# A change to a kernel

A Trainium2 kernel in raw Bass. Each change is traced through the code before it is run; then its result is given, and at the end why.

## The inputs

From the reference program:

~~~python
D_MODEL = 1024
BATCH = 1
SEQ = 1024
DEPTH = 1
MIX_W = D_MODEL
M_HEADS = 4
M_HEAD_DIM = MIX_W // (2 * M_HEADS)
M_W = M_HEADS * M_HEAD_DIM
M_CHUNK = 128
CONV_K = 5
N_GATE = 4 * M_HEADS
A_HEADS = 4
A_V_DIM = (MIX_W - M_W) // A_HEADS
A_NOPE = A_V_DIM
A_ROPE = A_NOPE // 2
A_W = A_HEADS * A_V_DIM
Q_LORA = 3 * D_MODEL // 8
KV_LORA = D_MODEL // 4
ROPE_BASE = 10000.0
Q_BLOCK = 128
N_GROUPS = 4
EXP_PER_GROUP = 8
N_EXPERTS = N_GROUPS * EXP_PER_GROUP
TOP_K = 2
D_EXPERT = D_MODEL // 2
MOE_BLOCK = 128
POS_OFFSET_MAX = 1024
LN_EPS = 1e-5
RMS_EPS = 1e-6
IN_SIZES = (M_W, M_W, M_W, M_W, N_GATE, Q_LORA, KV_LORA, A_ROPE)
N_IN = 4 * M_W + N_GATE + Q_LORA + KV_LORA + A_ROPE
kernel_name = 'hymba_mlstm_mla_hmoe_deepnorm_encoder'
_drawn_inputs = setup_inputs
def setup_inputs(seed: int = 0) -> dict:
    key = jax.random.key(seed)
    ks = iter(jax.random.split(key, 48))
    f32 = jnp.float32
    L, D = DEPTH, D_MODEL
    beta = (8.0 * DEPTH) ** -0.25
    def nrm(shape, scale):
        return scale * jax.random.normal(next(ks), shape, f32)
    x = nrm((BATCH, SEQ, D), 1.0)
    c = nrm((BATCH, D), 1.0)
    positions = (jnp.arange(SEQ, dtype=jnp.int32)[None, :]
                 + jax.random.randint(next(ks), (BATCH, 1), 0, POS_OFFSET_MAX, dtype=jnp.int32))
    fb = jnp.linspace(3.0, 6.0, M_HEADS, dtype=f32)
    zb = jnp.zeros((M_HEADS,), f32)
    gate_base = jnp.stack([zb, fb, zb, fb])
    return {
        'x': x,
        'c': c,
        'positions': positions,
        'w_ada': nrm((L, D, 6 * D), 0.5 * D ** -0.5),
        'b_ada': nrm((L, 6 * D), 0.02),
        'w_in': nrm((L, D, N_IN), D ** -0.5),
        'conv_w': nrm((L, CONV_K, 2 * M_W), CONV_K ** -0.5),
        'conv_b': nrm((L, 2 * M_W), 0.02),
        'gate_b': gate_base[None] + nrm((L, 4, M_HEADS), 0.1),
        'mh_norm_g': 1.0 + nrm((L, M_W), 0.02),
        'q_norm_g': 1.0 + nrm((L, Q_LORA), 0.02),
        'kv_norm_g': 1.0 + nrm((L, KV_LORA), 0.02),
        'w_uq': nrm((L, Q_LORA, A_HEADS * (A_NOPE + A_ROPE)), Q_LORA ** -0.5),
        'w_ukv': nrm((L, KV_LORA, A_HEADS * (A_NOPE + A_V_DIM)), KV_LORA ** -0.5),
        'attn_norm_g': 1.0 + nrm((L, A_W), 0.02),
        'w_out': nrm((L, MIX_W, D), beta * MIX_W ** -0.5),
        'ln1_g': 1.0 + nrm((L, D), 0.02),
        'ln1_b': nrm((L, D), 0.02),
        'w_rg': nrm((L, D, N_GROUPS), D ** -0.5),
        'b_rg': nrm((L, N_GROUPS), 0.01),
        'w_re': nrm((L, D, N_EXPERTS), D ** -0.5),
        'b_re': nrm((L, N_EXPERTS), 0.01),
        'w_gate': nrm((L, N_EXPERTS, D, D_EXPERT), D ** -0.5),
        'w_up': nrm((L, N_EXPERTS, D, D_EXPERT), D ** -0.5),
        'w_down': nrm((L, N_EXPERTS, D_EXPERT, D), beta * D_EXPERT ** -0.5),
        'ln2_g': 1.0 + nrm((L, D), 0.02),
        'ln2_b': nrm((L, D), 0.02),
    }
def setup_inputs(seed=0):
    import zlib
    import numpy as np
    out = dict(_drawn_inputs(seed))
    spreads = {}
    factors = {'conv_b': 8.0,
     'mh_norm_g': 22.0,
     'q_norm_g': 8.0,
     'kv_norm_g': 4.097,
     'attn_norm_g': 14.253,
     'b_rg': 8.0,
     'b_re': 5.828,
     'ln2_g': 7.73,
     'ln2_b': 7.83}
    for name, (base, spread) in spreads.items():
        noise = np.random.default_rng([zlib.crc32(name.encode()), seed]).standard_normal(out[name].shape)
        drawn = base * np.exp(spread * noise) if base else spread * noise
        out[name] = jnp.asarray(drawn.astype(out[name].dtype))
    for name, factor in factors.items():
        out[name] = (out[name] * factor).astype(out[name].dtype)
    return out
~~~

## The kernel

This version passes the check below. Parts that the changes do not touch are left out, as marked.

~~~python
from contextlib import ExitStack, contextmanager
import numpy as np
import concourse.bass as bass
from concourse import mybir
F32 = mybir.dt.float32
I32 = mybir.dt.int32
ALU = mybir.AluOpType
ACT = mybir.ActivationFunctionType
AX = mybir.AxisListType.X
P = 128
D = 1024
T = 1024
TT = T // P
KD = D // P
# ... lines 15 to 19 left out
FE = 512
KF = FE // P
# ... lines 22 to 27 left out
EARLY = 2 * D // 512
GATED = 4
LATE = 4 * D // 512 - GATED
OOB = 4096
LC = 32
LB = NB * P
# ... lines 34 to 39 stand in the diff
C_IM99 = C_SEL + H * P
C_INV = C_IM99 + 32
C_IOTA = C_INV + 32
C_PCOL = C_IOTA + P
C_END = C_PCOL + 1
def constants():
# ... lines 46 to 56 left out
    c[::32, C_SUM:C_SUM + P] = 1
# ... lines 58 to 66 left out
        self.eng, self.sem, self.n, self.off = eng, sem, 0, 0
# ... lines 68 to 87 left out
class Kernel:
    def __init__(self, nc, ins, out):
        self.nc, self.i, self.out = nc, ins, out
        self.ctx = ExitStack()
        self.live = []
        self.scratch_dram()
    def sb(self, name, shape, dt=F32, ctx=None):
        return (ctx or self.ctx).enter_context(self.nc.sbuf_tensor(name, shape, dt))
    def sem(self, name):
        self.live.append(self.nc.alloc_semaphore(name=name))
        return self.live[-1]
# ... lines 99 to 102 left out
    def scratch_dram(self):
        d = lambda n, s, dt=F32: self.nc.dram_tensor(n, s, dt, kind="Internal").ap()
        self.u2d = d("u2_rows", (T, D))
        self.x1d = d("x1_rows", (T, D))
        self.ybuf = d("expert_rows", (2 * T, D))
        self.md = d("m_rows_by_head", (2, H, T))
        self.ad, self.bd = d("a_rows_by_head", (2 * H * T,)), d("log_f_sums", (2 * TT * H,))
    def build(self):
        nc = self.nc
        with self.ctx:
            self.ps = self.ctx.enter_context(nc.psum_tensor("ps", [P, 8, 512], F32))
            self.cst = self.sb("cst", [P, C_END])
# ... lines 115 to 120 stand in the diff
                self.tab = self.sb("sin_cos", [P, 2, TT, 32], ctx=mix)
                self.lat_g = self.sb("lat_g", [P, QL // P + KVL // P], ctx=mix)
                self.kr2 = self.sb("kr_rotated", [P, TT, 2, RO], ctx=mix)
                self.hm = self.sb("mlstm_rows", [P, TT, H * HD], ctx=mix)
                self.lat_in = self.sb("lat_in", [P, TT * (QL + KVL + RO)], ctx=mix)
                by_tile = lambda at, n: self.lat_in[:, TT * at:TT * (at + n)].rearrange("p (t n) -> p t n", t=TT)
                self.cq, self.ckv, self.kr = by_tile(0, QL), by_tile(QL, KVL), by_tile(QL + KVL, RO)
                self.gt = self.sb("gates", [P, TT, 16], ctx=mix)
                self.uT = self.sb("uT", [P, KD, T], ctx=mix)
# ... lines 130 to 136 stand in the diff
                        self.project_tokens()
                    self.qkT = self.sb("qkT", [P, 8, T], ctx=up)
                    self.project_channels(up)
                    self.mlstm(up)
# ... lines 141 to 148 left out
            self.g2, self.b2 = self.sb("ln2_g", [P, D]), self.sb("ln2_b", [P, D])
            self.experts()
    def c(self, at, n=P, parts=P):
        return self.cst[0:parts, at:at + n]
    def project_tokens(self):
        nc, ps, cst, mod = self.nc, self.ps, self.cst, self.mod
# ... lines 155 to 165 left out
        w_ada = self.i["w_ada"].rearrange("(p k) n -> p k n", k=KD)
# ... lines 167 to 170 left out
        ca, wt = self.ca, self.wt
        cols = [(0, 512), (512, 512), (1024, 400), (1424, 320)]
        with ExitStack() as x, nc.Block() as block:
            cc = self.sb("c_cols", [P, KD], ctx=x)
            brow = self.sb("b_ada_rows", [32, P], ctx=x)
            part = mod[:, 4, :].rearrange("p (j n) -> p j n", j=2)
            modc = self.sb("mod_cols", [P, 2, KD], ctx=x)
            xs = self.sb("x_tiles", [P, 2, D], ctx=x)
            xn = self.sb("x_normed_tiles", [P, 2, D], ctx=x)
# ... lines 180 to 186 left out
            def _(sp):
                sp.dma_start(cc[:], self.i["c"].rearrange("(p k) -> p k", k=KD)).then_inc(s_c, 16)
                sp.dma_start(xs[:, 0], x_t[0]).then_inc(s_x[0], 16)
                for n in range(EARLY):
                    sp.dma_start(w[n], w_ada[:, :, n * 512:n * 512 + 512]).then_inc(s_w[n], 16)
# ... lines 192 to 205 left out
            def _(dve):
# ... lines 207 to 221 left out
                def modulated(t):
                    dve.wait_ge(s_tr, t + 1)
                    for k in range(4, KD):
                        op = nc.vector.tensor_scalar(self.uT[:, k, t * P:(t + 1) * P], ps[:, 1, (k - 4) * P:(k - 3) * P],
                                                     modc[:, SC, k:k + 1], modc[:, SH, k:k + 1], ALU.mult, ALU.add)
                    op.then_inc(s_ud, 1)
# ... lines 228 to 242 left out
                modulated(0)
                for t in range(TT):
# ... lines 245 to 247 left out
                    if t + 1 < TT:
                        modulated(t + 1)
                    narrow(t)
            @block.scalar
            def _(act):
                with nc.allow_non_contiguous_dma("one column of ones"):
                    act.dma_start(cst[:, C_ID:C_ID + P], self.i["consts"][:, C_ID:C_ID + P]).then_inc(s_const, 16)
                    act.dma_start(cst[:, C_SUM:C_SUM + 1], self.i["consts"][:, C_SUM:C_SUM + 1]).then_inc(s_const, 16)
                act.dma_start(brow[:], self.i["b_ada"][0:32 * P].rearrange("(a n) -> a n", n=P)).then_inc(s_brow, 16)
                act.wait_ge(s_c, 16)
                nc.scalar.activation(ca[:], cc[:], ACT.Silu).then_inc(s_cact, 1)
                def partial(n):
# ... lines 260 to 262 left out
                    nc.scalar.copy(part[:, n % 2], ps[:, 2 + n % 2, :]).then_inc(s_part, 1)
# ... lines 264 to 266 left out
                def modulated(t):
                    act.wait_ge(s_tr, t + 1)
                    for k in range(4):
                        op = nc.scalar.activation(self.uT[:, k, t * P:(t + 1) * P], ps[:, 0, k * P:(k + 1) * P], ACT.Identity,
                                                  bias=modc[:, SH, k:k + 1], scale=modc[:, SC, k:k + 1])
                    op.then_inc(s_ua, 1)
# ... lines 273 to 275 left out
                def latents(t):
                    act.wait_ge(s_g[3], t + 1)
                    nc.scalar.copy(self.ckv[:, t, :], ps[:, 5, 0:256])
                    nc.scalar.copy(self.kr[:, t, :], ps[:, 5, 256:320]).then_inc(s_e[3], 1)
# ... lines 280 to 282 left out
                for c0, c1 in ((C_ID + P, C_SUM), (C_SUM + 1, C_END)):
                    act.dma_start(cst[:, c0:c1], self.i["consts"][:, c0:c1]).then_inc(s_rest, 16)
                act.wait_ge(s_mod, 1)
                modulated(0)
# ... lines 287 to 351 left out
    def project_channels(self, up):
        nc, ps = self.nc, self.ps
# ... lines 354 to 379 left out
        w_ada = self.i["w_ada"].rearrange("(p k) n -> p k n", k=KD)
        with ExitStack() as x, nc.Block() as block:
# ... lines 382 to 394 left out
            rows = self.sb("a_rows", [H, 2, T], ctx=x)
# ... lines 396 to 411 left out
            def _(sp):
# ... lines 413 to 431 left out
                sp.dma_start(rows[:], self.ad.rearrange("(d h x) -> h d x", d=2, h=H)).then_inc(s_rows, 16)
# ... lines 433 to 439 left out
                sp.dma_start(self.md.rearrange("d h t -> h d t"), rows[:]).then_inc(s_mst, 16)
# ... lines 441 to 444 left out
                for d in range(2):
                    at = d * (TT - 1) * P
                    sp.dma_start(self.mb0[:, d], self.md[d][:, at:at + P].partition_broadcast(P)).then_inc(self.s_mb[d][0], 16)
                sp.dma_start(self.w_late0, w_ada[:, :, EARLY * 512:EARLY * 512 + PC]).then_inc(self.s_lw[0], 16)
            @block.gpsimd
            def _(pool):
                nc.gpsimd.memset(step[:], 0.0).then_inc(s_zero, 1)
                pool.wait_ge(s_mg, 16)
                nc.gpsimd.tensor_tensor(self.hm[:], self.hm[:], mg.unsqueeze(1).to_broadcast([P, TT, H * HD]), ALU.mult).then_inc(s_gm, 1)
                pool.wait_ge(s_gm, 1)
            @block.tensor
            def _(pe):
                m_ = nc.tensor
# ... lines 458 to 478 left out
                m_.transpose(ps[0:64, 5, 0:P], ahc[:].rearrange("p d h c -> p (d h c)"), self.c(C_ID)).then_inc(s_at, 1)
# ... lines 480 to 482 left out
                m_.transpose(ps[:, 6, 0:64], mT[:], self.cst[0:64, C_ID:C_ID + 64]).then_inc(s_mc, 1)
# ... lines 484 to 490 left out
            def _(act):
# ... lines 492 to 503 left out
                for c in range(7):
# ... lines 505 to 508 left out
                    a.copy(raw[:, j, 2:T + 2], ps[:, 2 * j:2 * j + 2, :].rearrange("p a b -> p (a b)")).then_inc(s_raw[j], 1)
# ... lines 510 to 513 left out
                a.copy(raw[:, 1, 2:T // 2 + 2], ps[:, 2, :]).then_inc(s_lraw, 1)
# ... lines 515 to 520 left out
                a.copy(raw[:, 1, T // 2 + 2:T + 2], ps[:, 3, :]).then_inc(s_lraw, 1)
# ... lines 522 to 525 left out
            def _(dve):
# ... lines 527 to 532 left out
                for y in (1, 0):
                    for d in range(2):
                        ch.link(v.tensor_tensor(g2[:, y, d], gt5[:, y, d], gb5[:, y, d].unsqueeze(1).to_broadcast([P, TT, H]), ALU.add))
# ... lines 536 to 539 left out
                ch.link(v.tensor_tensor(ang, pf[:].unsqueeze(2).to_broadcast([P, TT, 32]),
                                        self.c(C_INV, 32).unsqueeze(1).to_broadcast([P, TT, 32]), ALU.mult))
# ... lines 542 to 581 left out
                def convolved_last():
                    dve.wait_ge(s_act[1], 3)
                    for n, (t0, t1) in enumerate(SPLIT):
                        dve.wait_ge(s_lraw, n + 1)
                        part = acc[:, 1, t0:t1]
                        ch.link(v.tensor_scalar(part, raw[:, 1, t0:t1], cw[:, 7, 0:1], cw[:, 7, 5:6], ALU.mult, ALU.add))
                        for tap in range(1, 5):
                            op = v.scalar_tensor_tensor(out=part, in0=raw[:, 1, t0 + tap:t1 + tap], scalar=cw[:, 7, tap:tap + 1], in1=part,
# ... lines 590 to 603 left out
                def maxima():
                    dve.wait_ge(s_rows, 48)
                    st = step[:].rearrange("h d c t -> h d (c t)")
                    v.tensor_tensor_scan(rows[:, 0, :], st[:, 0, :], rows[:, 0, :], 0.0, ALU.add, ALU.max).then_inc(s_M, 1)
                    v.tensor_tensor_scan(rows[:, 1, :][:, ::-1], st[:, 1, :][:, ::-1], rows[:, 1, :][:, ::-1], 0.0, ALU.add, ALU.max).then_inc(s_M, 1)
# ... lines 609 to 638 left out
    def mlstm(self, up):
        nc, ps = self.nc, self.ps
# ... lines 641 to 645 left out
        s_lb = [self.sem(f"b_ada_late_loaded{r}") for r in range(4)]
        s_lp, s_lpc, s_ls, s_late = (self.sem(n) for n in ("late_partial", "late_partial_copied", "late_spread", "late_ready"))
        w_ada = self.i["w_ada"].rearrange("(p k) n -> p k n", k=KD)
# ... lines 649 to 651 left out
        with ExitStack() as x, nc.Block() as block:
# ... lines 653 to 658 left out
            w_late = [self.w_late0, sb("w_ada_late", [P, KD, PC])[:]]
            part = sb("late_partial", [P, PC])
            late_rows = [self.mod[:, 2, :], self.mod[:, 3, :], self.mod[:, 4, :], self.gate2[:]]
            late = lambda n: late_rows[n // 4][:, n % 4 * PC:(n % 4 + 1) * PC]
            HALVES = [(i, d) for i in range(TT) for d in range(2)]
# ... lines 664 to 666 left out
            def _(sp):
                def modulation(n):
                    if n > 1:
                        sp.wait_ge(s_lp, n - 1)
                    at = EARLY * 512 + n * PC
                    sp.dma_start(w_late[n % 2], w_ada[:, :, at:at + PC]).then_inc(s_lw[n % 2], 16)
# ... lines 673 to 677 left out
                def bias(r):
                    at = EARLY * 512 + r * D
                    sp.dma_start(late_rows[r], self.i["b_ada"][at:at + D].partition_broadcast(P)).then_inc(s_lb[r], 16)
                maxima(*HALVES[2])
                maxima(*HALVES[3])
                bias(0)
                modulation(1)
# ... lines 685 to 691 stand in the diff
                        bias(k // 4 + 1)
# ... lines 693 to 699 stand in the diff
                a = nc.scalar
                def decays(i, d):
# ... lines 702 to 724 left out
                keys(0, 1)
                decays(1, 0)
# ... lines 727 to 736 stand in the diff
            def _(pe):
                t = nc.tensor
# ... lines 739 to 781 left out
                def partial(n):
# ... lines 783 to 785 left out
                    for k in range(KD):
                        j = 32 * (k % 4)
                        m = t.matmul(ps[j:j + 32, 7, 0:PC], self.ca[:, k:k + 1].to_broadcast([P, 32]), w_late[n % 2][:, k, :], start=k < 4, stop=k >= 4)
                    m.then_inc(s_lp, 1)
                def spread(n):
                    pe.wait_ge(s_lpc, n + 1)
                    t.matmul(ps[:, 7, PC:2 * PC], self.c(C_SUM), part[:], start=True, stop=True).then_inc(s_ls, 1)
                scores(0, 0)
                key_turns(0, 0)
                scores(0, 1)
                partial(0)
                key_turns(0, 1)
# ... lines 798 to 810 stand in the diff
                ch = Chain(dve, s_v)
                po = ps[:, 3:5, 0:2 * hn].rearrange("p b (h e) -> p b h e", h=2)
                def masked(i, d):
# ... lines 814 to 816 left out
                    v.tensor_tensor(w[:, d], mb[i % 2][:, d], self.c((C_MFW, C_MBW)[d]).unsqueeze(1).to_broadcast([P, H, P]), ALU.add).then_inc(S["mm"][d], 1)
# ... lines 818 to 827 left out
                def rows(i, d):
# ... lines 829 to 835 left out
                    v.tensor_tensor(self.hdir[:, d, c:c + 1, :].rearrange("p a (b h e) -> p (a b) h e", b=2, h=2),
                                    po[:, :, :, 0:HD], den4.to_broadcast([P, 2, 2, HD]), ALU.mult).then_inc(S["h"][d], 1)
# ... lines 838 to 847 left out
                def modulated(k):
                    if k % 4 == 0:
                        dve.wait_ge(s_lb[k // 4], 16)
                    dve.wait_ge(s_ls, k + 1)
                    v.scalar_tensor_tensor(out=late(k), in0=ps[:, 7, PC:2 * PC], scalar=0.0 if k // 4 == 1 else 1.0, in1=late(k),
                                           op0=ALU.add, op1=ALU.add).then_inc(s_late, 1)
                masked(0, 0)
                masked(0, 1)
                v.memset(cst8[:], 0.0).then_inc(s_c0, 1)
                dve.wait_ge(s_c0, 1)
                weighted(0, 0)
# ... lines 859 to 865 stand in the diff
                    rows(i, d)
# ... lines 867 to 873 stand in the diff
            self.attend()
    def latent_projections(self, at):
        nc, ps = self.nc, self.ps
# ... lines 877 to 880 left out
        self.qnT = self.sb("qnT", [P, TT + 1, H, P], ctx=at)
        self.qrT = self.sb("qrT", [P, TT + 1, 2, P], ctx=at)
        self.knT = self.sb("knT", [P, H, T], ctx=at)
        self.krT = self.sb("krT", [P, T], ctx=at)
        self.va = self.sb("va", [P, TT, H * HD], ctx=at)
        s_cen, s_sq, s_var, s_std = (self.sem(n) for n in ("mln_centred", "mln_squared", "mln_var", "mln_std"))
        NL = QL // P + KVL // P
        with ExitStack() as x, nc.Block() as block:
# ... lines 889 to 894 left out
            bc = lambda ap: ap.unsqueeze(2).to_broadcast([P, H, HD])
# ... lines 896 to 908 left out
            def _(dve):
# ... lines 910 to 913 left out
                def norm(t):
                    dve.wait_ge(s_tr, t + 1)
                    ch.link(v.tensor_tensor(tn[:, 0:QL].unsqueeze(1), self.cq[:, bass.ds(t, 1), :],
                                            self.rlat[:, 0, bass.ds(t, 1)].unsqueeze(2).to_broadcast([P, 1, QL]), ALU.mult))
                    v.tensor_tensor(tn[:, QL:QL + KVL].unsqueeze(1), self.ckv[:, bass.ds(t, 1), :],
                                    self.rlat[:, 1, bass.ds(t, 1)].unsqueeze(2).to_broadcast([P, 1, KVL]), ALU.mult).then_inc(s_n, 1)
                def rotate(t):
# ... lines 921 to 926 left out
                    sn = self.tab[:, 0, bass.ds(t, 1), :].to_broadcast([P, H, 32])
                    cs = self.tab[:, 1, bass.ds(t, 1), :].to_broadcast([P, H, 32])
# ... lines 929 to 962 left out
            def _(act):
# ... lines 964 to 966 left out
                def key_tile(t):
                    act.wait_ge(s_tr, t + 1)
                    a.copy(tn[:, QL + KVL:].rearrange("p (a b c) -> p a b c", a=1, b=2), self.kr2[:, bass.ds(t, 1)]).then_inc(s_kr, 1)
                def turned(t, j):
# ... lines 971 to 974 left out
                    a.copy(self.krT[:, bass.ds(t * P, P)], ps[:, NL // 4, (NL % 4) * P:(NL % 4 + 1) * P]).then_inc(s_tre, 1)
                def copies(t):
                    act.wait_ge(s_qn, t + 1)
                    a.copy(self.qnT[:, bass.ds(t, 1)], ps[:, 2, :].rearrange("p (a h t) -> p a h t", a=1, h=H)).then_inc(s_qne, 1)
                    act.wait_ge(s_va, t + 1)
                    a.copy(self.va[:, bass.ds(t, 1), :], ps[:, 5, :].rearrange("p (a n) -> p a n", a=1)).then_inc(s_vae, 1)
                    act.wait_ge(s_qrt, t + 2)
                    a.copy(self.qrT[:, bass.ds(t, 1)], ps[:, 6, 0:2 * P].rearrange("p (a b t) -> p a b t", a=1, b=2)).then_inc(s_qrte, 1)
# ... lines 983 to 1005 left out
            def _(pe):
                m_ = nc.tensor
# ... lines 1008 to 1011 left out
                def turn(t):
# ... lines 1013 to 1015 left out
                    for j in range(NL + 1):
                        m = m_.transpose(ps[:, j // 4, (j % 4) * P:(j % 4 + 1) * P], tn[:, j * P:(j + 1) * P], ident)
                    m.then_inc(s_tr, 1)
                def products1(t, j):
# ... lines 1020 to 1022 left out
                    for h in range(H):
                        for k in range(KVL // P):
                            m = m_.matmul(ps[:, 3, h * P:(h + 1) * P], wkv[:, k, h * 256:h * 256 + P], cT[:, j, nq + k, :],
# ... lines 1026 to 1056 left out
    def attend(self):
        nc, ps = self.nc, self.ps
        s_q, s_S, s_nm, s_p, s_t, s_td, s_ta, s_o, s_oe, s_v = (self.sem(n) for n in (
            "q_tile", "pair_scores", "neg_max", "probs", "probs_turned", "pT_dve", "pT_act", "attn_out", "attn_copied", "att_dve"))
        with ExitStack() as x, nc.Block() as block:
# ... lines 1062 to 1073 left out
            def _(pe):
                m_ = nc.tensor
# ... lines 1076 to 1114 left out
            def _(act):
                a = nc.scalar
                a.copy(qs[:], self.qnT[:, 0])
                a.copy(qrs[:], self.qrT[:, 0]).then_inc(s_q, 1)
# ... lines 1119 to 1122 left out
                def turned(n, j):
                    act.wait_ge(s_t, n + 1)
                    if j == 0:
                        a.copy(pT[:, 0, 4:8, :], ps[:, 5, :].rearrange("p (k t) -> p k t", k=4)).then_inc(s_ta, 1)
                    else:
                        a.copy(pT[:, 1].rearrange("p k t -> p (k t)"), ps[:, 4:6, :].rearrange("p a b -> p (a b)")).then_inc(s_ta, 1)
                with act.Fori(0, TT) as t:
                    for g in range(2):
# ... lines 1131 to 1134 left out
                        if g == 0:
                            act.wait_ge(s_S, t * 2 + 2)
                            a.copy(qs[:], self.qnT[:, bass.ds(t + 1, 1)].rearrange("p a h t -> p (a h) t"))
                            a.copy(qrs[:], self.qrT[:, bass.ds(t + 1, 1)].rearrange("p a h t -> p (a h) t")).then_inc(s_q, 1)
# ... lines 1139 to 1172 left out
    def output_projection(self):
        nc, ps, mod = self.nc, self.ps, self.mod
# ... lines 1175 to 1182 left out
        with ExitStack() as x, nc.Block() as block:
# ... lines 1184 to 1221 left out
            def _(act):
# ... lines 1223 to 1227 left out
                def turned(t):
                    for half in range(2):
# ... lines 1230 to 1232 left out
                        a.copy(hT[:, t % 2, 4 * half:4 * half + 4, :].rearrange("p k t -> p (k t)"), ps[:, half, :]).then_inc(s_hT, 1)
# ... lines 1234 to 1239 left out
                def u2_turned(t):
                    for half in range(2):
# ... lines 1242 to 1244 left out
                        a.copy(uT[:, 4 * half:4 * half + 4].rearrange("p k t -> p (k t)"), ps[:, 4 + half, :]).then_inc(s_uT, 1)
                def logits(t):
                    act.wait_ge(s_l, t + 1)
                    a.copy(self.lg[:, t, :], ps[:, 6, 0:NG + E]).then_inc(s_le, 1)
# ... lines 1249 to 1269 left out
            def _(pe):
                m_ = nc.tensor
                ident = self.c(C_ID)
                def turn(t):
                    for half, rows in enumerate((self.hm, self.oa)):
# ... lines 1275 to 1278 left out
                        for k in range(4):
                            m = m_.transpose(ps[:, half, k * P:(k + 1) * P], rows[:, t, k * P:(k + 1) * P], ident)
                        m.then_inc(s_ht, 1)
                def products(t, half):
                    if t > 0:
                        pe.wait_ge(s_ye, 2 * (t - 1) + half + 1)
                    for k in range(KD):
                        if half == 0 and k % 4 == 0:
                            pe.wait_ge(s_hT, 2 * t + k // 4 + 1)
                        m = m_.matmul(ps[:, 2 + half, :], hT[:, t % 2, k, :], wo[:, k, half * 512:half * 512 + 512], start=k == 0, stop=k == KD - 1)
                    m.then_inc(s_y, 1)
                def u2_turn(t):
                    for half in range(2):
# ... lines 1292 to 1294 left out
                        for k in range(4 * half, 4 * half + 4):
                            m = m_.transpose(ps[:, 4 + half, (k % 4) * P:(k % 4 + 1) * P], u2[:, t % 2, k * P:(k + 1) * P], ident)
                        m.then_inc(s_ut, 1)
                def logits(t):
# ... lines 1299 to 1302 left out
                    for k in range(KD):
                        if k % 4 == 0:
                            pe.wait_ge(s_uT, 2 * t + k // 4 + 1)
                        m = m_.matmul(ps[:, 6, 0:NG + E], uT[:, k, :], wr[:, k, :], start=k == 0, stop=k == KD - 1)
# ... lines 1307 to 1372 left out
    def experts(self):
        nc, ps, ctx = self.nc, self.ps, self.ctx
        s_v, s_d, s_e, s_d2, s_e2, s_A, s_rank, s_cols, s_rows, s_tbl = (self.sem(n) for n in (
            "rt_dve", "g_shifted", "g_exp", "e_gap", "e_exp", "assigned", "ranked", "table_columns", "table_rows", "block_table_ready"))
        s_ids, s_hot, s_map, s_asg, s_lasg, s_first = (self.sem(n) for n in (
# ... lines 1378 to 1380 left out
        s_x0, s_xg, s_xt, s_xT, s_G, s_U, s_sg, s_h, s_ht, s_hT, s_Y, s_yd, s_out = (self.sem(n) for n in (
            "slots_cleared", "slots_gathered", "x_turned", "xT_copied", "gate_product", "up_product", "gate_silu", "h_ready", "hid_turned", "hidT_ready",
            "down_product", "y_gated", "y_scattered"))
# ... lines 1384 to 1389 stand in the diff
        wd_d = self.i["w_down"].rearrange("e (k p) f -> e p k f", p=P)
        yq = self.ybuf.rearrange("r (q d) -> (r q) d", q=4)
        Q = D // 4
# ... lines 1393 to 1399 left out
        with ExitStack() as x, nc.Block() as block:
            sb = lambda n, s, dt=F32: self.sb(n, s, dt, ctx=x)
            wg, wu = sb("w_gate_sb", [P, 2, KD, FE]), sb("w_up_sb", [P, 2, KD, FE])
            wd = sb("w_down_sb", [P, 2, KF, D])
            lwg, lwu, lwd = sb("light_gate_sb", [P, KD, FE]), sb("light_up_sb", [P, KD, FE]), sb("light_down_sb", [P, KF, D])
            xg = sb("x_slots", [P, D])
# ... lines 1406 to 1408 left out
            ys = sb("y_slots", [P, D])
            xl = sb("light_x", [LC, D])
# ... lines 1411 to 1424 left out
            at_col = [buf[:, 0:TT * NCOL].rearrange("p (t c) -> p t c", t=TT) for buf in (sg, h)]
# ... lines 1426 to 1445 left out
            z = wd[:].rearrange("p a k d -> p (a k) d")
            pairs = [buf.rearrange("p (t k d) -> p t k d", k=2, d=D) for buf in (
# ... lines 1448 to 1464 stand in the diff
                    le = entry(sp, 6, b, E - 1)
                    sp.wait_ge(s_lG, b + 1)
                    sp.wait_ge(s_xt, b + 1)
                    sp.dma_start(lwg[:], wg_d[bass.ds(le, 1)].rearrange("a p k f -> p (a k) f")).then_inc(s_lgu, 16)
                    sp.dma_start(lwu[:], wu_d[bass.ds(le, 1)].rearrange("a p k f -> p (a k) f")).then_inc(s_lgu, 16)
                    sp.wait_ge(s_lY, b + 1)
                    sp.dma_start(lwd[:], wd_d[bass.ds(le, 1)].rearrange("a p k f -> p (a k) f")).then_inc(s_ld, 16)
                    new = entry(sp, 3, b, 1)
                    with sp.If(new > 0):
# ... lines 1474 to 1476 left out
                        for j, (src, dst) in enumerate(((wg_d, wg), (wu_d, wu), (wd_d, wd))):
                            sp.wait_ge(s_w[j], landed)
                            sp.wait_ge(s_used[j], b + 1)
                            buf = (w + 2 * j + 1) % 2
                            sp.dma_start(dst[:, bass.ds(buf, 1)].rearrange("p a k f -> p (a k) f"),
# ... lines 1482 to 1494 left out
            def _(pool):
# ... lines 1496 to 1522 left out
                pool.wait_ge(s_asg, 1)
# ... lines 1524 to 1542 left out
            def _(pe):
                m_ = nc.tensor
                ident = self.c(C_ID)
                def turn():
                    for k in range(KD):
                        m = m_.transpose(ps[:, k // 4, (k % 4) * P:(k % 4 + 1) * P], xg[:, k * P:(k + 1) * P], ident)
                    m.then_inc(s_xt, 1)
                def turn_light(bank):
                    for k in range(KD):
                        m = m_.transpose(ps[:, bank, k * LC:(k + 1) * LC], xl[:, k * P:(k + 1) * P], self.cst[0:LC, C_ID:C_ID + LC])
# ... lines 1553 to 1555 left out
                m_.matmul(ps[:, 1, 0:TT * E], self.c(C_ONE), Af, start=True, stop=True).then_inc(s_rank, 1)
                m_.matmul(ps[:, 0, 0:TT * E], self.c(C_US), Af, start=True, stop=False)
                for t in range(TT - 1):
# ... lines 1559 to 1564 stand in the diff
                        m = m_.matmul(ps[:, 3, 0:NCOL], at_row[k][:, t, :], at_col[k][:, t, :], start=k + t == 0, stop=k == 1 and t == TT - 1)
                m.then_inc(s_map, 1)
                pe.wait_ge(s_cols, 1)
# ... lines 1568 to 1573 stand in the diff
                    pe.sem_inc(s, 1)
                for s in s_w:
# ... lines 1576 to 1580 left out
                with turns(pe, n) as b:
                    w = entry(pe, 1, b, E)
                    buf = w % 2
                    pe.wait_ge(s_xT, b + 1)
                    for dst, wt, s, s_done, bank in ((s_sg, wg, s_w[0], s_G, 2), (s_h, wu, s_w[1], s_U, 3)):
                        pe.wait_ge(dst, b + 1)
                        pe.wait_ge(s, w * 16 + 16)
                        for k in range(KD):
                            m = m_.matmul(ps[:, bank, :], xT[:, k, :], wt[:, bass.ds(buf, 1), k, :].rearrange("p a f -> p (a f)"),
# ... lines 1590 to 1594 left out
                    def light_gate_up(ks):
                        for k in ks:
                            for j in range(4):
                                m = m_.matmul(ps[j * LC:(j + 1) * LC, 7, 0:HF], xlT[:, k, :],
                                              (lwg, lwu)[j // 2][:, k, (j % 2) * HF:(j % 2 + 1) * HF], start=k == 0, stop=k == KD - 1)
                        return m
                    def down(half, ks):
                        for k in ks:
                            m = m_.matmul(ps[:, 5 + half, :], hT[:, k, :],
                                          wd[:, bass.ds(buf, 1), k, half * 512:half * 512 + 512].rearrange("p a f -> p (a f)"),
# ... lines 1605 to 1611 left out
                    for k in range(KF):
                        m = m_.transpose(ps[:, 4, k * P:(k + 1) * P], h[:, k * P:(k + 1) * P], ident)
# ... lines 1614 to 1623 left out
                    for c in range(2):
                        m = m_.transpose(ps[:, 4, c * 2 * LC:(c + 1) * 2 * LC], hl[64:P, c * P:(c + 1) * P], self.cst[64:P, C_ID + 64:C_ID + P])
# ... lines 1626 to 1630 left out
                    for k in range(KF):
                        for j in range(4):
                            m = m_.matmul(ps[j * LC:(j + 1) * LC, 4, 256:256 + Q], hlT[:, k % 2, (k // 2) * LC:(k // 2 + 1) * LC],
                                          lwd[:, k, j * Q:(j + 1) * Q], start=k == 0, stop=k == KF - 1)
                    m.then_inc(s_lY, 1)
                    down(1, range(KF // 2, KF)).then_inc(s_Y, 1)
                def residual(t):
# ... lines 1638 to 1640 left out
                    for half in range(2):
                        m_.matmul(sums(t, half), al[:], x1[:, t, half * 512:half * 512 + 512], start=True, stop=False)
                def rows_of_experts(t):
                    pe.wait_ge(s_y[t], 16)
                    pe.wait_ge(s_dg, 2 * t + 2)
                    for k in range(2):
                        for half in range(2):
                            m = m_.matmul(sums(t, half), dg[:, t % 2, k, :], yt(t)[:, k, half * 512:half * 512 + 512], start=False, stop=k == 1)
# ... lines 1649 to 1665 left out
            def _(act):
                a = nc.scalar
                ident = self.c(C_ID)
                a.mul(al[:], ident, ALPHA).then_inc(s_al, 1)
                act.wait_ge(s_d, 1)
# ... lines 1671 to 1676 stand in the diff
                act.wait_ge(s_xt, 1)
                a.copy(xT[:].rearrange("p k t -> p (k t)"), ps[:, 0:2, :].rearrange("p a b -> p (a b)")).then_inc(s_xT, 1)
                act.wait_ge(s_lxt, 1)
                a.copy(xlT[:].rearrange("p k t -> p (k t)"), ps[:, 7, 0:KD * LC]).then_inc(s_lxT, 1)
                with turns(act, n) as b:
# ... lines 1682 to 1685 left out
                    a.copy(xT[:].rearrange("p k t -> p (k t)"), ps[:, 0:2, :].rearrange("p a b -> p (a b)")).then_inc(s_xT, 1)
# ... lines 1687 to 1690 left out
                    a.copy(xlT[:].rearrange("p k t -> p (k t)"), ps[:, 0, 0:KD * LC]).then_inc(s_lxT, 1)
# ... lines 1692 to 1703 left out
            def _(dve):
# ... lines 1705 to 1707 left out
                b3 = lambda ap, n: ap.unsqueeze(2).to_broadcast([P, TT, n])
                im4 = self.c(C_IM99, NG).unsqueeze(1).to_broadcast([P, TT, NG])
                im32 = self.c(C_IM99, E).unsqueeze(1).to_broadcast([P, TT, E])
                lk(v.tensor_tensor(self.lg[:], self.lg[:], self.br[:].unsqueeze(1).to_broadcast([P, TT, NG + E]), ALU.add))
# ... lines 1712 to 1719 left out
                lk(v.tensor_tensor(em[:].rearrange("p t (g e) -> p t g e", g=NG), e32.rearrange("p t (g e) -> p t g e", g=NG),
                                   gx[:, 2].unsqueeze(3).to_broadcast([P, TT, NG, EG]), ALU.add))
# ... lines 1722 to 1756 left out
                lk(v.tensor_tensor(em[:], ps[:, 0, 0:TT * E].rearrange("p (t e) -> p t e", e=E), base[:].unsqueeze(1).to_broadcast([P, TT, E]), ALU.add))
# ... lines 1758 to 1765 left out
                def one_hots(k):
                    iota = lambda n: self.c(C_IOTA, n).unsqueeze(1).to_broadcast([P, TT, n])
# ... lines 1768 to 1796 left out
                v.tensor_scalar(tok[:], smap[:, 0:NB], 1, None, ALU.arith_shift_right).then_inc(s_asg, 1)
# ... lines 1798 to 1804 left out
                dve.wait_ge(s_rows, 1)
                row = lambda j: ps[0:1, 2, j * NB:(j + 1) * NB]
                for at, j in ((0, 0), (6, 1), (1, 2), (3, 3), (2, 4)):
# ... lines 1808 to 1815 stand in the diff
                    v.tensor_copy(gate2q[q * LC:(q + 1) * LC, :], self.gate2[q * LC:(q + 1) * LC, q * Q:(q + 1) * Q]).then_inc(s_gq, 1)
                dve.wait_ge(s_gq, 4)
                with turns(dve, n) as b:
# ... lines 1819 to 1834 left out
                    v.tensor_tensor(ys[:].rearrange("p (a d) -> p a d", a=2), ps[:, 5:7, :], self.gate2[:].rearrange("p (a d) -> p a d", a=2), ALU.mult).then_inc(s_yd, 1)
                cb = Chain(dve, s_cv)
                dve.wait_ge(self.s_again, 32)
                for t in range(TT):
                    j, bank = t % 2, SUM_BANKS[t % 4]
                    rows = ps[:, bank:bank + 2, :].rearrange("p a b -> p (a b)")
# ... lines 1841 to 1845 left out
                    v.scalar_tensor_tensor(out=z[:, t], in0=rows, scalar=mv[:, 0:1], in1=self.g2[:], op0=ALU.subtract, op1=ALU.mult).then_inc(s_read, 1)
# ... lines 1847 to 1850 left out
SHAPES = {
    "x": (T, D), "c": (D,), "positions": (T,), "w_ada": (D, 6 * D), "b_ada": (6 * D,), "w_in": (D, 2768), "conv_w": (5, D), "conv_b": (D,),
    "gate_b": (16,), "mh_norm_g": (512,), "q_norm_g": (QL,), "kv_norm_g": (KVL,), "w_uq": (QL, 768), "w_ukv": (KVL, 1024), "attn_norm_g": (512,),
    "w_out": (D, D), "ln1_g": (D,), "ln1_b": (D,), "w_rg": (D, NG), "b_rg": (NG,), "w_re": (D, E), "b_re": (E,),
    "w_gate": (E, D, FE), "w_up": (E, D, FE), "w_down": (E, FE, D), "ln2_g": (D,), "ln2_b": (D,),
}
def kernel(**inputs):
# ... lines 1858 to 1863 left out
    out = nc.dram_tensor("out_rows", (T, D), F32, kind="ExternalOutput").ap()
    Kernel(nc, ins, out).build()
    r = run_bass_kernel_spmd(nc, [arrays], core_ids=[0])
    return r.results[0]["out_rows"].reshape(1, T, D)
~~~

## The check

Each version is built for the chip and then run in the instruction-level simulator with its race detector on. The run must end, and the outputs must be finite and agree with the reference within bounds. A version can fail by a data race, a semaphore race, a deadlock, NaN or inf, wrong values, a read of memory that it has not written, or a refusal by the build. The simulator fills memory that was never written with NaN and refuses most reads of bytes that still belong to an earlier tile.

## Change 1, to the kernel above

~~~diff
--- before.py
+++ after.py
@@ -34,6 +34,8 @@
 NSLOT = LB + NB * LC
 NCOL = NSLOT // P
 PC = 256
+IN_MIX = 3 * D // PC
+IN_ROUTING = D // PC
 C_ID, C_UFW, C_UBW, C_E127, C_E0, C_ONE, C_MFW, C_MBW, C_US = (i * P for i in range(9))
 C_SUM = 9 * P
 C_SEL = 10 * P
@@ -115,6 +117,7 @@
             self.gate2 = self.sb("gate2", [P, D])
             self.lg = self.sb("logits", [P, TT, NG + E])
             self.br = self.sb("b_router", [P, NG + E])
+            self.ca = self.sb("c_act", [P, KD])
             with ExitStack() as mix:
                 self.mod = self.sb("mod", [P, 5, D], ctx=mix)
                 self.rlat = self.sb("lat_rstd", [P, 2, TT], ctx=mix)
@@ -130,7 +133,6 @@
                 with ExitStack() as up:
                     self.vaug = self.sb("vaug", [P, TT, H, HD + 1], ctx=up)
                     with ExitStack() as first:
-                        self.ca = self.sb("c_act", [P, KD], ctx=up)
                         self.wt = self.sb("w_in_tok", [P, KD, NTOK], ctx=first)
                         self.s_wqk = [self.sem(f"w_qk_loaded{j}") for j in range(2)]
                         self.w_qk = self.mod[:, 2:4, :].rearrange("p j (k n) -> p j k n", k=KD)
@@ -685,7 +687,8 @@
                 maxima(*HALVES[4])
                 maxima(*HALVES[5])
                 for k in range(len(HALVES) - 2):
-                    modulation(k + 2)
+                    if k + 2 < IN_MIX:
+                        modulation(k + 2)
                     if k + 6 < len(HALVES):
                         maxima(*HALVES[k + 6])
                     if k % 4 == 1 and k // 4 < 3:
@@ -693,7 +696,7 @@
                 with nc.allow_non_contiguous_dma("gains with a channel to a partition"):
                     sp.dma_start(self.lat_g[:, 0:QL // P], self.i["q_norm_g"].rearrange("(k p) -> p k", p=P)).then_inc(self.s_gg[0], 16)
                     sp.dma_start(self.lat_g[:, QL // P:], self.i["kv_norm_g"].rearrange("(k p) -> p k", p=P)).then_inc(self.s_gg[1], 16)
-                sp.wait_ge(s_lp, len(HALVES) - 1)
+                sp.wait_ge(s_lp, IN_MIX)
                 sp.dma_start(self.wkv, self.i["w_ukv"].rearrange("(k p) n -> p k n", p=P)).then_inc(self.s_wkv, 16)
             @block.scalar
             def _(act):
@@ -727,10 +730,11 @@
                 for k in range(len(HALVES)):
                     if k + 3 < len(HALVES):
                         decays(*HALVES[k + 3])
-                    act.wait_ge(s_lp, k + 1)
-                    if k > 0:
-                        act.wait_ge(s_ls, k)
-                    a.copy(part[:], ps[:, 7, 0:PC]).then_inc(s_lpc, 1)
+                    if k < IN_MIX:
+                        act.wait_ge(s_lp, k + 1)
+                        if k > 0:
+                            act.wait_ge(s_ls, k)
+                        a.copy(part[:], ps[:, 7, 0:PC]).then_inc(s_lpc, 1)
                     if k + 2 < len(HALVES):
                         keys(*HALVES[k + 2])
             @block.tensor
@@ -798,13 +802,14 @@
                 pe.wait_ge(s_c0, 1)
                 for k, (i, d) in enumerate(HALVES):
                     outer(i, d)
-                    if k > 0:
+                    if 0 < k < IN_MIX:
                         partial(k)
                     memory(i, d)
                     if k + 2 < len(HALVES):
                         scores(*HALVES[k + 2])
                         key_turns(*HALVES[k + 2])
-                    spread(k)
+                    if k < IN_MIX:
+                        spread(k)
             @block.vector
             def _(dve):
                 v = nc.vector
@@ -859,7 +864,7 @@
                 weighted(0, 1)
                 masked(1, 0)
                 for k, (i, d) in enumerate(HALVES):
-                    if k > 0:
+                    if 0 < k <= IN_MIX:
                         modulated(k - 1)
                     if k + 3 < len(HALVES):
                         masked(*HALVES[k + 3])
@@ -867,7 +872,6 @@
                     state(i, d)
                     if k + 2 < len(HALVES):
                         weighted(*HALVES[k + 2])
-                modulated(len(HALVES) - 1)
     def attention(self):
         with ExitStack() as at:
             self.latent_projections(at)
@@ -1384,6 +1388,9 @@
         s_lgu, s_ld, s_lxg, s_lxt, s_lxT, s_lG, s_lsg, s_lh, s_lht, s_lhT, s_lY, s_lyd, s_lout = (self.sem(f"light_{n}") for n in (
             "gate_up_loaded", "down_loaded", "gathered", "x_turned", "xT_copied", "gate_up_product", "silu", "h_ready", "hid_turned", "hidT_ready",
             "down_product", "y_copied", "y_scattered"))
+        s_wl = self.sem("w_ada_gate2_loaded")
+        s_gp, s_gpc, s_gs, s_g2 = (self.sem(n) for n in ("gate2_partial", "gate2_partial_copied", "gate2_spread", "gate2_ready"))
+        w_ada = self.i["w_ada"].rearrange("(p k) n -> p k n", k=KD)
         s_yfree, s_lyfree, s_gq = self.sem("y_slots_free"), self.sem("light_y_free"), self.sem("gate2_quarters_ready")
         wg_d = self.i["w_gate"].rearrange("e (p k) f -> e p k f", p=P)
         wu_d = self.i["w_up"].rearrange("e (p k) f -> e p k f", p=P)
@@ -1448,17 +1455,25 @@
                 wu[:].rearrange("p a k f -> p (a k f)"), lwg[:].rearrange("p k f -> p (k f)"), lwu[:].rearrange("p k f -> p (k f)"))]
             yt = lambda t: pairs[0][:, t] if t < 4 else pairs[t // 2 - 1][:, t % 2]
             sums = lambda t, half: ps[:, SUM_BANKS[t % 4] + half, :]
+            w_late = [buf.rearrange("p k n -> p (k n)")[:, j * KD * PC:(j + 1) * KD * PC].rearrange("p (k n) -> p k n", k=KD)
+                      for buf in (lwg[:], lwu[:]) for j in range(2)]
+            gpart = lwd[:].rearrange("p k d -> p (k d)")[:, 0:IN_ROUTING * PC].rearrange("p (i n) -> p i n", n=PC)
+            gbank = (4, 5, 6, 3)
             s_used = (s_G, s_U, s_Y)
             count = lambda eng: eng.value_load(tbl[0:1, 4, 0:1], min_val=1, max_val=NB - 1)
             entry = lambda eng, row, b, hi: eng.value_load(tbl[0:1, row, bass.ds(b, 1)], min_val=0, max_val=hi)
             @block.sync
             def _(sp):
+                at = 5 * D
+                for i in range(IN_ROUTING):
+                    sp.dma_start(w_late[i], w_ada[:, :, at + i * PC:at + (i + 1) * PC]).then_inc(s_wl, 16)
                 sp.dma_start(self.g2[:], self.i["ln2_g"].partition_broadcast(P)).then_inc(self.s_again, 16)
                 sp.dma_start(self.b2[:], self.i["ln2_b"].partition_broadcast(P)).then_inc(self.s_again, 16)
                 sp.wait_ge(s_first, 1)
                 first = sp.value_load(first_e[0:1, 0:1], min_val=0, max_val=E - 1)
                 for j, (src, dst) in enumerate(((wg_d, wg), (wu_d, wu), (wd_d, wd))):
                     sp.dma_start(dst[:, 1], src[bass.ds(first, 1)].rearrange("a p k f -> p (a k) f")).then_inc(s_w[j], 16)
+                sp.wait_ge(s_gs, IN_ROUTING)
                 sp.wait_ge(s_tbl, 7)
                 n = count(sp)
                 with turns(sp, n) as b:
@@ -1559,6 +1574,13 @@
                     m = m_.matmul(ps[:, 0, (t + 1) * E:TT * E].rearrange("p (t e) -> p t e", e=E), self.c(C_ONE),
                                   A[:, t:t + 1, :].to_broadcast([P, TT - 1 - t, E]), start=False, stop=t == TT - 2)
                 m.then_inc(s_rank, 1)
+                pe.wait_ge(s_wl, 16 * IN_ROUTING)
+                for i in range(IN_ROUTING):
+                    for k in range(KD):
+                        j = 32 * (k % 4)
+                        m = m_.matmul(ps[j:j + 32, gbank[i], 0:PC], self.ca[:, k:k + 1].to_broadcast([P, 32]), w_late[i][:, k, :], start=k < 4, stop=k >= 4)
+                    m.then_inc(s_gp, 1)
+                pe.wait_ge(s_gpc, IN_ROUTING)
                 for k in range(2):
                     pe.wait_ge(s_hot, k + 1)
                     for t in range(TT):
@@ -1568,6 +1590,9 @@
                 for j in range(5):
                     m = m_.matmul(ps[:, 2, j * NB:(j + 1) * NB], col[:, j:j + 1].to_broadcast([P, P]), self.c(C_ID, NB), start=True, stop=True)
                 m.then_inc(s_rows, 1)
+                pe.wait_ge(s_asg, 1)
+                for i in range(IN_ROUTING):
+                    m_.matmul(ps[:, gbank[i], PC:2 * PC], self.c(C_SUM), gpart[:, i, :], start=True, stop=True).then_inc(s_gs, 1)
                 pe.wait_ge(s_tbl, 7)
                 n = count(pe)
                 for s in (s_G, s_U, s_Y, s_ht, s_lG, s_lY, s_lht):
@@ -1671,6 +1696,9 @@
                 a.activation(gx[:, 1], gx[:, 1], ACT.Exp).then_inc(s_e, 1)
                 act.wait_ge(s_d2, 1)
                 a.activation(eg[:], eg[:], ACT.Exp).then_inc(s_e2, 1)
+                for i in range(IN_ROUTING):
+                    act.wait_ge(s_gp, i + 1)
+                    a.copy(gpart[:, i, :], ps[:, gbank[i], 0:PC]).then_inc(s_gpc, 1)
                 act.wait_ge(s_tbl, 7)
                 n = count(act)
                 act.sem_inc(s_sg, 1)
@@ -1808,8 +1836,13 @@
                     v.tensor_copy(tbl[:, at], row(j)).then_inc(s_tbl, 1)
                 v.tensor_scalar(tbl[:, 5], row(2), 16.0, 16.0, ALU.mult, ALU.add).then_inc(s_tbl, 1)
                 v.tensor_tensor(tbl[:, 4, 0:1], bend[0:1, E - 1:E], lend[0:1, E - 1:E], ALU.max).then_inc(s_tbl, 1)
+                for i in range(IN_ROUTING):
+                    dve.wait_ge(s_gs, i + 1)
+                    rows = self.gate2[:, i * PC:(i + 1) * PC]
+                    v.scalar_tensor_tensor(out=rows, in0=ps[:, gbank[i], PC:2 * PC], scalar=1.0, in1=rows, op0=ALU.add, op1=ALU.add).then_inc(s_g2, 1)
                 dve.wait_ge(s_tbl, 7)
                 n = count(dve)
+                dve.wait_ge(s_g2, IN_ROUTING)
                 for s in (s_h, s_yd, s_lh, s_lyd):
                     dve.sem_inc(s, 1)
                 for q in range(4):
~~~

### Trace

1. The hunks in order.
 - Constants: `IN_MIX = 3 * D // PC` is 3072/256 = 12, and `IN_ROUTING = D // PC` is 4.
 - `build`: `self.ca` moves from the `up` stack to the outer stack, 8 floats (32 bytes) per partition.
 - `mlstm`, sync: weight chunks 12 to 15 are dropped, and the `s_lp` wait before the `wkv` load goes from 15 to 12.
 - `mlstm`, scalar, tensor and vector: partial, copy, spread and `modulated` are bounded to chunks 0 to 11, and the last `modulated(15)` is gone.
 - `experts`: five semaphores and a `w_ada` view. The views `w_late` (in `lwg`, `lwu`) and `gpart` (in `lwd`) use PSUM banks `gbank = (4, 5, 6, 3)`.
 - `experts`, engines: sync loads four chunks, tensor makes partials and spreads, scalar copies, vector finishes `gate2`.

2. Counts in `mlstm`. `HALVES` has 8 × 2 = 16 entries.
 - Before, chunks 0 to 15 filled `late_rows[0..3]`, and row 3 was `self.gate2`.
 - Now `partial(0)` precedes the loop and `if 0 < k < IN_MIX` gives 1 to 11. Scalar copies 0 to 11, `spread` runs 0 to 11, and `0 < k <= IN_MIX` makes `modulated(0)` at k = 1 through `modulated(11)` at k = 12.
 - Sync issues chunk 1 early and chunks 2 to 11 in the loop, and chunk 0 was prefetched in `project_channels`. All twelve agree, with no wait left short.

3. Is the lowered wait `sp.wait_ge(s_lp, IN_MIX)` reachable, and does it cover the weight buffers?
 - Twelve partials give `s_lp` = 12, so it is reachable. The last readers of both `w_late` slots are chunks 10 and 11, which value 12 covers.
 - What else `self.wkv` may lie over is in lines left out.

4. Waits leaving with the removed iterations.
 - Scalar loses `s_lp` and `s_ls` waits for k = 12 to 15. Whether `keys` or `decays` relied on them lies in lines left out.
 - Vector loses `modulated(12)` to `modulated(15)`. `modulated(12)` had `if k % 4 == 0: dve.wait_ge(s_lb[k // 4], 16)`, that is, the wait on `s_lb[3]`.

5. Is the transfer behind `s_lb[3]` gone too?
 - The line `if k % 4 == 1 and k // 4 < 3:` followed by `bias(k // 4 + 1)` is unchanged. It fires at k = 1, 5, 9 with r = 1, 2, 3.
 - At k = 9 sync still issues `sp.dma_start(late_rows[3], ...partition_broadcast(P)).then_inc(s_lb[3], 16)`. `late_rows[3]` is `self.gate2[:]`, so the bias load into `gate2` remains, with b_ada offset 2048 + 3·1024 = 5120.
 - The bytes are wanted, because the new vector line adds `in1=rows` from `gate2`. The only printed wait on them is no longer executed.

6. Does something else order that DMA before the new read?
 - The read in `experts` is preceded by `dve.wait_ge(s_gs, i + 1)`. That chain is `s_wl` (w_ada loads) → `s_gp` → `s_gpc` → `s_gs`, and none of it waits on the bias DMA's own count. Other vector waits printed there are `s_rows`, `s_tbl` and then `s_g2`. `s_lb` is a local name of `mlstm`, so `experts` has no handle on it.
 - Could a later DMA from the sync queue stand in, for example `self.s_wkv`? The Trainium skill's DMA page says completion is not FIFO per issuing engine, and only the full 16 means that all data landed.
 - Could the end of the `mlstm` block stand in? Its barrier code is not printed. The kernel carries `self.s_wkv` and `self.s_gg` on the object for transfers whose consumers come later, which suggests that leaving a block does not wait for transfers. An engine join orders engines, not this outstanding DMA write from the sync queue.
 - So no wait on the bias DMA's own count stands between the DMA write of `gate2` and the vector read and write of `gate2` in the printed lines. The long time between them is no edge.

7. The new routing data path.
 - `lwg` holds 8 × 512 = 4096 floats per partition. Each chunk takes 8 × 256 = 2048, so two per buffer and four in all fit. `gpart` takes 4 × 256 = 1024 of 4096 in `lwd`.
 - All four loads share `s_wl`, and the only wait is the full 64, so no intermediate value is trusted.
 - `self.ca` is written by the scalar Silu in `project_tokens` and now outlives `up`, so its bytes are still valid.

8. Overwriting the borrowed buffers. Sync waits `s_gs` ≥ 4 before its loop reloads `lwg`, `lwu` and `lwd`. `s_gs` follows `s_gpc` = 4 and all partials, so both the weights and `gpart` have been read. Whether unseen routing scratch aliases these buffers cannot be told.

9. PSUM accumulation.
 - For k = 0 to 3, `start` opens quadrants 0, 32, 64, 96, and k = 4 to 7 adds to the same quadrants, so their written-bits stay separate.
 - Tensor waits `s_gpc` = 4 before the map matmuls reuse bank 3.
 - The bank 3 spread follows `s_asg`, whose producer reads `smap`. The copy into `smap` is in lines left out.

10. Later bank reuse. The up product writes bank 3 only after `s_h`, which vector increments after `dve.wait_ge(s_g2, IN_ROUTING)`. The down product in banks 5 and 6 comes later in that turn. No collision appears.

11. Could the new waits form a cycle?
 - Scalar serves `s_gp` after `s_e2`; tensor waits `s_gpc` after the ranks; vector issues `s_asg` before waiting `s_rows`.
 - Sync's `s_gs` wait comes after the loads that feed it. The printed order has no cycle.

12. Arithmetic and operands. `scalar=1.0` matches the old `k // 4 == 3` case, columns `5 * D + i * PC` match the old offsets, and the vector line has one PSUM input. Values are right if the bias has landed.

13. Weighing. The orphaned bias DMA into `gate2` has no wait on its own count on any schedule the printed waits allow, so a race detector may report it even where the timing gives good values. A clear of the unwaited `s_lb[3]` could be flagged instead, but no such clear is printed. A pass would need a block exit or detector that treats outstanding queue transfers as complete. The forecast is a data race on `gate2`.

Verdict before the run: it fails with a data race (chance of passing: 22 in 100).

### Result

The version failed with a semaphore race.

~~~text
SemaphoreRace: Pool (I-2681) clears semaphore 215:b_ada_late_loaded3 from 16 to 0 but is not ordered after these increments of it, which may then land after it:
  SP (I-1421) (incremented it to 16)
~~~

## Trying a fix

Steps 4 to 6 found the orphaned wait. Pool I-2681 clears semaphore 215, `b_ada_late_loaded3`, unordered after SP I-1421, the increment of `bias(3)`. The vector engine must again wait for 16 inside `mlstm`, where `s_lb` is in scope; that also orders the load before the `gate2` update.

~~~diff
--- before.py
+++ after.py
@@ -873,4 +873,5 @@
                     if k + 2 < len(HALVES):
                         weighted(*HALVES[k + 2])
+                dve.wait_ge(s_lb[3], 16)
     def attention(self):
         with ExitStack() as at:
~~~

The load behind `s_lb[3]` is issued once at k = 9 and adds 16, so the wait is reachable and restores the vector engine's order before the clear. It adds no cycle, since nothing that sync needs follows it in the vector stream. The remaining risk is a second fault in `experts`, where left-out lines may use `lwg`, `lwu`, `lwd` or banks 4, 5 and 6. The printed waits there look complete, so a pass is likely. Chance of passing: 86 in 100.

The patched version passed the check.

The pass confirms that a wait on `s_lb[3]` at the end of the vector stream satisfies the checker; the patched version was not run on a chip. It cures the fault and keeps the moved chunks. What it gives up is that vector may not leave `mlstm` before the bias rows land. A wait on sync, which issues the load, is another possible place. That vector's wait orders `gate2` for `experts` follows from program order on vector.

## Why change 1 failed

The rule that decides the case comes from the message: a clear must be ordered after the increments it wipes out. Before the change, the wait at the head of `modulated(12)` put vector after the full count of `bias(3)`, ahead of the clear. The clearing code is not printed. The Trainium skill's DMA page says that data is known landed at the full 16. A chip could be harmed by a late increment, but that was not run.

The trace in hindsight. Steps 4 and 5 hold. The fault lies in step 13, which ranked the `gate2` access first and gave the clear of `s_lb[3]` too little weight because "no such clear is printed". The printed `self.live.append(self.nc.alloc_semaphore(name=name))` keeps the semaphores made through `sem` in a list, which hints at a later bulk clear. Where that clear stands relative to the read in `experts` is not printed. The run stopped at the semaphore and reported no race on `gate2`, so step 13's forecast of a data race, and the verdict that repeats it, named the wrong kind of failure. The missing wait found in step 6 was not reported by a run as a race on `gate2`; in the patched version the added wait puts it back. The counts of 12, 16 and 4 hold on recount.

To carry over. When a change shortens a consumer loop, list each DMA whose completion wait sat in the dropped iterations and check that the clear of its semaphore and each use of its data are still ordered after its completion. A lost completion wait may be reported at the clear of the semaphore rather than at the data, as it was here.
